# A change to a kernel

A Trainium2 kernel in raw Bass. Each change is traced through the code before it is run; then its result is given, and at the end why.

## The inputs

From the reference program:

~~~python
D_MODEL = 1024
BATCH = 1
SEQ = 256
DEPTH = 2
N_HEADS_A = 8
HEAD_DIM_A = 64
D_A = N_HEADS_A * HEAD_DIM_A
ATTN_PATTERNS = ((128, 1), (512, 4), (2048, 16))
ATTN_BLOCK = 128
NUM_BUCKETS = 32
MAX_DISTANCE = 2048
N_HEADS_M = 4
HEAD_DIM_M = 128
D_M = N_HEADS_M * HEAD_DIM_M
CONV_K = 4
MLSTM_CHUNK = 128
P_IN = 3 * D_A + 2 * D_M
D_FF = 2816
N_EXPERTS = 8
TOP_K = 2
D_FF_E = 3584
N_DENSE = (DEPTH + 1) // 2
N_MOE = DEPTH // 2
ALPHA = (2.0 * DEPTH) ** 0.25
BETA = (8.0 * DEPTH) ** -0.25
LN_EPS = 1e-5
CONV_CH = D_MODEL // 4
CONV_WIDTH = 31
MOBA_HEADS = 4
MOBA_HEAD_DIM = D_MODEL // 16
MOBA_WIDTH = MOBA_HEADS * MOBA_HEAD_DIM
MOBA_BLOCK = 256
MOBA_TOPK = 3
MOBA_Q_CHUNK = 64
GLA_HEADS = 4
GLA_WIDTH = D_MODEL // 2
GLA_DV = GLA_WIDTH // GLA_HEADS
GLA_DK = GLA_DV // 2
GLA_GATE_RANK = 16
GLA_TAU = 16.0
GLA_CHUNK = 32
MIX_WIDTH = CONV_CH + MOBA_WIDTH + GLA_WIDTH
FFN_CONV_WIDTH = 3
NORM_EPS = 1e-6
NEG_INF = -1e30
COL_A = 2 * CONV_CH
COL_B = 3 * MOBA_WIDTH
def setup_inputs(seed=0):
    out = dict(first_inputs(seed))
    for name, value in second_inputs(seed + 1).items():
        if name != "x":
            out[name + "_2"] = value
    return out
def setup_inputs(seed=0):
    import zlib
    import numpy as np
    out = dict(_drawn_inputs(seed))
    spreads = {}
    factors = {'b_gate': 8.0,
     'conv_b': 2.947,
     'm_norm_g': 6.485,
     'router_b': 7.921,
     'conv_b_2': 2.705,
     'conv_ln_b_2': 6.216,
     'gla_gate_b_2': 2.734,
     'ffn_conv_b_2': 3.057}
    for name, (base, spread) in spreads.items():
        noise = np.random.default_rng([zlib.crc32(name.encode()), seed]).standard_normal(out[name].shape)
        drawn = base * np.exp(spread * noise) if base else spread * noise
        out[name] = __import__('jax').numpy.asarray(drawn.astype(out[name].dtype))
    for name, factor in factors.items():
        out[name] = (out[name] * factor).astype(out[name].dtype)
    return out
~~~

## The kernel

This version passes the check below. Parts that the changes do not touch are left out, as marked.

~~~python
from contextlib import ExitStack
import numpy as np
import concourse.bass as bass
from concourse import mybir
ALU = mybir.AluOpType
ACT = mybir.ActivationFunctionType
F32 = mybir.dt.float32
F32R = mybir.dt.float32r
BF16 = mybir.dt.bfloat16
I32 = mybir.dt.int32
AX_X = mybir.AxisListType.X
P = 128
TT = 2
S = TT * P
D = 1024
KC = D // P
HALF = 512
NEG = -1e30
ALPHA = 4.0 ** 0.25
# ... lines 20 to 27 left out
D_FF = 2816
E_N, D_FF_E = 8, 3584
CW = 31
HB, HDB = 4, 64
GH, GDK, GDV = 4, 64, 128
# ... lines 33 to 38 left out
UW = KC * 256
STEP = 3
FFC = 256
MIX1_UNITS = 27
DENSE_STEPS = D_FF // FFC
MOE_STEPS = D_FF_E // FFC
LAYER1_UNITS = MIX1_UNITS + STEP * DENSE_STEPS
EXPERT_UNITS = STEP * MOE_STEPS
MIX2_UNITS = 15
LAYER2_UNITS = MIX2_UNITS + STEP * DENSE_STEPS
MOE_UNIT0 = LAYER1_UNITS + MIX1_UNITS
BLOCK2_UNIT0 = 2 * MIX1_UNITS + STEP * DENSE_STEPS + E_N * EXPERT_UNITS
# ... lines 51 to 63 left out
def constants():
    parts = {}
    def put(name, value):
# ... lines 67 to 95 left out
class Count:
    def __init__(self, const, terms=()):
        self.const, self.terms = const, tuple(terms)
    def __add__(self, n):
        if isinstance(n, Count):
            return Count(self.const + n.const, self.terms + n.terms)
        return Count(self.const + n, self.terms)
    def loop(self, register, step):
        return Count(self.const, self.terms + ((register, step),))
    def value(self, scale=1, plus=0):
        out = self.const * scale + plus
        for register, k in self.terms:
            out = register * (k * scale) + out
        return out
    def turns(self, ring):
        assert all(k % ring == 0 for _, k in self.terms)
        return Count(self.const // ring, [(r, k // ring) for r, k in self.terms])
# ... lines 113 to 120 left out
def spread(ap, axis, n):
    ap = ap.unsqueeze(axis)
    shape = list(ap.shape)
    shape[axis] = n
    return ap.to_broadcast(shape)
def build(nc, A, out):
    ctx = ExitStack()
    with ctx:
        def sb(name, shape, dt=F32, scope=None):
            return (scope or ctx).enter_context(nc.sbuf_tensor(name, shape, dt))
        S_ = Signals(nc, ctx)
# ... lines 132 to 144 left out
        zeros = sb("zeros", [32, HALF], BF16)
        stat = sb("stat", [P, 192])
        norm_gb = sb("norm_gb", [P, 2, D])
        K = {}
        def const_tile(name, group, scope=None):
# ... lines 150 to 156 left out
        ident, ones = K["ident"], K["ones"]
        with ExitStack() as b1:
            cst1 = const_tile("cst1", CONST1, b1)
            bias = sb("bias", [P, HA, S], scope=b1)
            with ExitStack() as m1:
# ... lines 162 to 192 left out
                with ExitStack() as s:
                    ga = sb("ga", [P, TT, FFC], scope=s)
                    gm = sb("gm", [P, TT, FFC], scope=s)
            relb = merged[0:BUCKETS, 0, :].rearrange("p (h m) -> p h m", h=HA)
            relrow = merged[0:BUCKETS, 1, 0:HA]
            with ExitStack() as s:
                sa = sb("sa", [P, 2, HALF], scope=s)
# ... lines 200 to 206 stand in the diff
                rb = sb("rb", [P, E_N], scope=s)
                lg = sb("lg", [P, TT, E_N], scope=s)
                cmp2 = sb("cmp2", [P, 2, E_N, E_N], scope=s)
                rt = sb("rt", [P, 6, TT, E_N], scope=s)
        with ExitStack() as b2:
# ... lines 212 to 246 left out
            with ExitStack() as s:
# ... lines 248 to 251 left out
                h2f = sb("h2f", [P, 2, HALF], scope=s)
                h2_hi = sb("h2_hi", [P, 2, 2, S], F32R, scope=s)
                h2_lo = sb("h2_lo", [P, 2, 2, S], F32R, scope=s)
# ... lines 255 to 261 stand in the diff
        def bank(b, *shape):
            n = int(np.prod(shape))
            v = ps[:, b:b + -(-n // HALF), :].rearrange("p b n -> p (b n)")[:, 0:n]
            if len(shape) == 2:
                v = v.rearrange("p (a b) -> p a b", a=shape[0])
# ... lines 267 to 272 stand in the diff
                slot = u.const % RAW
                sp.wait_ge(S_.lo_ready, u.value(plus=1))
                dst = raw[:, slot, 0:width].rearrange("p (k n) -> p k n", k=src.shape[1])
                sp.dma_start(dst, src).then_inc(raw_landed[slot], 16)
            def columns(w, c0, n):
                return w.rearrange("(k p) n -> p k n", p=P)[:, :, c0:c0 + n]
            def feed_forward(u, w13, w2, steps):
                hidden = steps * FFC
                def val(j):
                    return w13[:, 0:hidden].rearrange("(k p) (j n) -> p k j n", p=P, n=FFC)[:, :, j, :]
                def gat(j):
                    return w13[:, hidden:2 * hidden].rearrange("(k p) (j n) -> p k j n", p=P, n=FFC)[:, :, j, :]
                def down(j):
                    return w2.rearrange("(j c p) n -> p j c n", p=P, c=2)[:, j, :, :]
                load(u, val(0), UW)
                load(u + 1, gat(0), UW)
                pairs = (steps - 1) // 2
                with sp.Fori(0, pairs) as i:
                    for q in range(2):
                        at = (u + (2 + STEP * q)).loop(i, 2 * STEP)
                        load(at, val(i * 2 + (1 + q)), UW)
                        load(at + 1, gat(i * 2 + (1 + q)), UW)
                        load(at + 2, down(i * 2 + q), UW)
                for j in range(2 * pairs + 1, steps):
                    at = u + (2 + STEP * (j - 1))
                    load(at, val(j), UW)
                    load(at + 1, gat(j), UW)
                    load(at + 2, down(j - 1), UW)
                load(u + (STEP * steps - 1), down(steps - 1), UW)
            sp.dma_start(cst[:], A["const0"]).then_inc(S_.start_loaded, 16)
            sp.dma_start(cst1[:], A["const1"]).then_inc(S_.start_loaded, 16)
            sp.dma_start(cst_init[:], A["const3"]).then_inc(S_.start_loaded, 16)
            sp.dma_start(onehot_sb[:], A["onehot"]).then_inc(S_.start_loaded, 16)
            sp.dma_start(relrow, A["rel_bias"]).then_inc(S_.start_loaded, 16)
            sp.dma_start(x[:], A["x"][0].rearrange("(t p) d -> p t d", p=P)).then_inc(S_.start_loaded, 16)
            with sp.Fori(0, 2) as L:
# ... lines 309 to 318 left out
                for n, (c0, w) in enumerate(WO_UNITS):
                    load(u + (22 + n), columns(A["w_o"][L], c0, w), KC * w)
                with sp.If(L == 0):
                    feed_forward(Count(MIX1_UNITS), A["ffn_w13"][0], A["ffn_w2"][0], DENSE_STEPS)
                with sp.Else():
# ... lines 324 to 331 stand in the diff
                for n in range(4):
                    load(u + (11 + n), columns(A["w_out_2"][L], 256 * n, 256), UW)
                feed_forward(u + MIX2_UNITS, A["ffn_w_up_2"][L], A["ffn_w_down_2"][L], DENSE_STEPS)
            sp.wait_ge(S_.result_ready, 1)
            sp.dma_start(out[0].rearrange("(t p) d -> p t d", p=P), xn[:]).then_inc(S_.result_stored, 16)
            sp.wait_ge(S_.result_stored, 16)
        @block.gpsimd
        def _(pool):
# ... lines 340 to 349 left out
            def norm_params(g, b, before):
                pool.wait_ge(S_.xn_ready, before)
                pool.dma_start(norm_gb[:, 0, :], over(g, D)).then_inc(S_.norm_loaded, 16)
                if b is not None:
                    pool.dma_start(norm_gb[:, 1, :], over(b, D)).then_inc(S_.norm_loaded, 16)
            pool.wait_ge(S_.bias_done, 1)
            with pool.Fori(0, 2) as L:
# ... lines 357 to 365 left out
                pool.dma_start(norm_gb[:, 0, :], over(A["ln_g"][L, 0], D)).then_inc(S_.norm_loaded, 16)
                pool.dma_start(norm_gb[:, 1, :], over(A["ln_b"][L, 0], D)).then_inc(S_.norm_loaded, 16)
# ... lines 368 to 404 left out
        def _(pe):
            def unit_parts(u, k, n):
                pe.wait_ge(S_.lo_ready, u.value(plus=RAW + 1))
                slot = u.const % SPL
                return [w[:, slot, 0:k * n].rearrange("p (k n) -> p k n", k=k) for w in (w_hi, w_lo)]
            def product(out, lhs, rhs, first, last):
                pe.matmul(out, lhs[0], rhs[0], start=first, stop=False)
                pe.matmul(out, lhs[0], rhs[1], start=False, stop=False)
                return pe.matmul(out, lhs[1], rhs[0], start=False, stop=last)
# ... lines 414 to 439 left out
            def open_sums():
                for b in range(4):
                    pe.matmul(ps[:, b, :], zeros[:, 0:P], zeros[:], start=True, stop=False)
            def close_sums():
                for b in range(4):
                    m = pe.matmul(ps[:, b, :], zeros[:, 0:P], zeros[:], start=False, stop=True)
                m.then_inc(S_.sums_closed, 1)
            def feed_forward(u, steps, count, hh, hl, sig):
                def up(at, b):
                    project_T(at, b)
                def step_up(j, at, odd, dyn):
                    pe.wait_ge(sig["h_ready"], dyn.value(plus=1))
                    up(at, 4 + 2 * odd)
                    up(at + 1, 5 + 2 * odd)
                def down(at, odd, dyn):
                    pe.wait_ge(sig["h_lo_ready"], dyn.value(plus=1))
                    w = unit_parts(at, 2, D)
                    for c in range(2):
                        for t in range(TT):
                            for h in range(2):
                                m = pe_sum(ps[:, 2 * t + h, :], [v[:, odd, c, t * P:(t + 1) * P] for v in (hh, hl)],
                                           [v[:, c, h * HALF:(h + 1) * HALF] for v in w])
                    m.then_inc(S_.unit_used, 1)
                def pe_sum(o, lhs, rhs):
                    return product(o, lhs, rhs, False, False)
                step_up(0, u, 0, count)
                pairs = (steps - 1) // 2
                with pe.Fori(0, pairs) as i:
                    for q in range(2):
                        at = (u + (2 + STEP * q)).loop(i, 2 * STEP)
                        j = (count + (1 + q)).loop(i, 2)
                        step_up(None, at, (1 + q) % 2, j)
                        down(at + 2, q, j + -1)
                for j in range(2 * pairs + 1, steps):
                    at = u + (2 + STEP * (j - 1))
                    step_up(j, at, j % 2, count + j)
                    down(at + 2, (j - 1) % 2, count + (j - 1))
                down(u + (STEP * steps - 1), (steps - 1) % 2, count + (steps - 1))
# ... lines 478 to 506 left out
            def mixer1(L, u):
# ... lines 508 to 629 left out
                transpose_x(merged, L * 12 + 8)
                for n, (c0, w) in enumerate(WO_UNITS):
                    o = [ps[:, 2 * t + c0 // HALF, c0 % HALF:c0 % HALF + w] for t in range(TT)]
# ... lines 633 to 639 stand in the diff
                    for k in range(KC):
# ... lines 641 to 654 stand in the diff
                def bank_free(n):
                    if n >= 4:
                        pe.wait_ge(S_.proj2_out, L * 11 + (n - 3))
# ... lines 658 to 669 left out
                pe.transpose(ps[:, 7, 162:250], rows2[0:88, 2, :], ident[0:88, 0:88]).then_inc(S_.p2_cols_psum, 1)
# ... lines 671 to 766 left out
            pe.transpose(ps[:, 0, 0:P], ident, ident).then_inc(S_.unit_used, SPL)
            pe.wait_ge(S_.relb_ready, 1)
            for h in range(HA):
                m = pe.matmul(ps[:, h, 0:BUCKET_W], relb[:, h, :], onehot_sb[:], start=True, stop=True)
            m.then_inc(S_.bvec_psum, 1)
            pe.wait_ge(S_.bvec_ready, 1)
# ... lines 773 to 787 stand in the diff
        @block.scalar
        def _(act):
            def split(u, width=UW):
                act.wait_ge(raw_landed[u.const % RAW], u.turns(RAW).value(16, 16))
                act.wait_ge(S_.unit_used, u.value(plus=1))
                act.activation(w_hi[:, u.const % SPL, 0:width], raw[:, u.const % RAW, 0:width], ACT.Copy)\
                   .then_inc(S_.hi_ready, 1)
            def split_next(u):
                for n in range(AHEAD):
                    split(u + n)
            def used(u):
                act.wait_ge(S_.unit_used, u.value(plus=SPL + 1))
            def x_parts(count):
                for b in range(4):
                    act.wait_ge(S_.xT_psum, count + b + 1)
                    act.activation(xT_hi[:, 2 * b:2 * b + 2, :], bank(4 + b, 2, S), ACT.Copy).then_inc(S_.xT_hi_ready, 1)
            def y_parts(src, dst, psum, count, done):
                for b in range(2):
                    act.wait_ge(psum, count + b + 1)
                    act.activation(dst[:, 2 * b:2 * b + 2, :], bank(6 + b, 2, S), ACT.Copy).then_inc(done, 1)
# ... lines 808 to 810 left out
            def feed_forward(u, steps, count, hh, sig, gated):
                def step(j, at, odd, dyn, first):
                    if not first:
                        split(at + 1)
                        split(at + 2)
                    gated(at, odd, dyn)
                    split(at + (2 if first else 3))
                    act.wait_ge(sig["h_ready"], dyn.value(plus=3))
                    act.activation(hh[:, odd], sig["h"][:, odd].rearrange("p (c n) -> p c n", c=2), ACT.Copy)\
                       .then_inc(sig["h_hi_ready"], 1)
                step(0, u, 0, count, True)
                pairs = (steps - 1) // 2
                with act.Fori(0, pairs) as i:
                    for q in range(2):
                        step(None, (u + (2 + STEP * q)).loop(i, 2 * STEP), (1 + q) % 2, (count + (1 + q)).loop(i, 2), False)
                for j in range(2 * pairs + 1, steps):
                    step(j, u + (2 + STEP * (j - 1)), j % 2, count + j, False)
            def silu1(at, odd, dyn):
# ... lines 829 to 839 left out
            def mixer1(L, u):
# ... lines 841 to 886 left out
                act.activation(stat[:, 16:24], stat[:, 16:24], ACT.Ln, bias=1.0).then_inc(S_.f_ln, 1)
# ... lines 888 to 891 left out
                act.activation(stat[:, 80:96], stat[:, 80:96], ACT.Exp).then_inc(S_.dexp_ready, 1)
# ... lines 893 to 909 left out
                for n, (c0, w) in enumerate(WO_UNITS):
                    k = n + AHEAD
                    split(u + (22 + k), KC * WO_UNITS[k][1] if k < len(WO_UNITS) else UW)
                layer_norm_root(L * 3 + 2)
                x_parts(L * 12 + 8)
            def layer_norm_root(count):
                square_root(S_.sqrt_in, S_.sqrt_out, count, stat[:, 120:122])
# ... lines 917 to 925 stand in the diff
                def out(n):
                    split(u + (n + AHEAD))
                    used(u + n)
                out(0)
                act.activation(avT[:, :, CW - 1:], bank(0, 2, S), ACT.Copy).then_inc(S_.proj2_out, 1)
# ... lines 931 to 933 left out
                act.activation(cols2[:], ps[:, 7, 0:250], ACT.Copy).then_inc(S_.p2_cols_ready, 1)
                act.wait_ge(S_.g16_psum, L + 1)
                act.activation(gT[:], ps[0:16, 6, 0:S], ACT.Copy).then_inc(S_.g16_ready, 1)
                out(2)
                act.activation(qbT[:], bank(2, 2, S), ACT.Copy).then_inc(S_.proj2_out, 1)
                out(3)
                act.activation(kbT[:], bank(3, 2, S), ACT.Copy).then_inc(S_.proj2_out, 1)
                out(4)
                act.activation(vb[:], bank(0, TT, 256), ACT.Copy).then_inc(S_.proj2_out, 1)
                out(5)
                act.activation(qcT[:], bank(1, 2, S), ACT.Copy, scale=float(GDK) ** -0.5).then_inc(S_.proj2_out, 1)
                out(6)
                act.activation(kcT[:], bank(2, 2, S), ACT.Copy).then_inc(S_.proj2_out, 1)
                out(7)
                act.activation(vc[:, :, 0:256], bank(3, TT, 256), ACT.Copy).then_inc(S_.proj2_out, 1)
# ... lines 949 to 958 left out
                act.activation(vc[:, :, 256:512], bank(0, TT, 256), ACT.Copy).then_inc(S_.proj2_out, 1)
                out(9)
                act.activation(rT[:, 0:2, :], bank(1, 2, S), ACT.Silu).then_inc(S_.proj2_out, 1)
                out(10)
                act.activation(rT[:, 2:4, :], bank(2, 2, S), ACT.Silu).then_inc(S_.proj2_out, 1)
# ... lines 964 to 970 left out
                for h in range(HB):
# ... lines 972 to 974 left out
                    act.activation(pT2[:, h % 2], bank(6 + h % 2, 3, P), ACT.Copy).then_inc(S_.pT2_ready, 1)
                square_root(S_.sqrt2_in, S_.sqrt2_out, L * 5 + 2, stat[:, 112:120])
                act.wait_ge(S_.yb_psum, L + 1)
                act.activation(yA_hi[:, 2:4, :], bank(6, 2, S), ACT.Copy).then_inc(S_.yT2_hi_ready, 1)
                act.wait_ge(S_.kd_psum, L + 1)
                act.activation(kd[:].rearrange("p t c n -> p (t c n)"), ps[:, 0, :], ACT.Copy).then_inc(S_.kd_ready, 1)
# ... lines 981 to 989 left out
                act.activation(yA_hi[:, 0:2, :], cvT[:], ACT.Copy).then_inc(S_.yT2_hi_ready, 1)
                square_root(S_.sqrt2_in, S_.sqrt2_out, L * 5 + 4, rv[:])
                for q in range(2):
                    act.wait_ge(S_.oc_ready, L * 2 + (q + 1))
                    act.activation(yM_hi[:, 2 * q:2 * q + 2, :], oc[:, 2 * q:2 * q + 2, :], ACT.Copy).then_inc(S_.yT2_hi_ready, 1)
# ... lines 995 to 999 left out
            act.activation(stat[:, 0:1], ones[:, 0:1], ACT.Copy).then_inc(S_.hi_ready, RAW)
            act.wait_ge(S_.bvec_psum, 1)
            act.activation(bvec[:], ps[:, :, 0:BUCKET_W], ACT.Copy).then_inc(S_.bvec_ready, 1)
            for n in range(AHEAD):
                split(Count(n))
            with act.Fori(0, 2) as L:
                mixer1(L, Count(0).loop(L, LAYER1_UNITS))
                with act.If(L == 0):
                    feed_forward(Count(MIX1_UNITS), DENSE_STEPS, Count(0), hT_hi, F1, silu1)
# ... lines 1009 to 1021 stand in the diff
                with act.If(L == 0):
                    split_next(at + STEP * DENSE_STEPS)
                with act.Else():
                    act.nop()
            square_root(S_.sqrt2_in, S_.sqrt2_out, 11, stat[:, 120:122])
        @block.vector
        def _(dve):
            def split(u, width=UW):
                dve.wait_ge(S_.hi_ready, u.value(plus=RAW + 1))
                dve.tensor_tensor(w_lo[:, u.const % SPL, 0:width], raw[:, u.const % RAW, 0:width],
                                  w_hi[:, u.const % SPL, 0:width].bitcast(F32), ALU.subtract).then_inc(S_.lo_ready, 1)
            def split_next(u):
                for n in range(AHEAD):
                    split(u + n)
            def used(u):
                dve.wait_ge(S_.unit_used, u.value(plus=SPL + 1))
# ... lines 1038 to 1043 left out
            def y_parts(dst, hi, ready, count, done):
                for b in range(2):
                    dve.wait_ge(ready, count + b + 1)
                    dve.tensor_tensor(dst[:, 2 * b:2 * b + 2, :], bank(6 + b, 2, S), hi[:, 2 * b:2 * b + 2, :].bitcast(F32),
# ... lines 1048 to 1057 stand in the diff
                dve.drain()
                for t in range(TT):
                    dve.bn_aggr(col(146 + 2 * t, 2), col(122 + 12 * t, 12))
# ... lines 1061 to 1077 left out
            def rms_norm(count, norms, done):
# ... lines 1079 to 1082 left out
                dve.tensor_scalar(col(120, 2), col(120, 2), 1.0 / D, RMS_EPS, ALU.mult, ALU.add).then_inc(S_.sqrt2_in, 1)
# ... lines 1084 to 1090 left out
            def feed_forward(u, steps, count, hh, hl, sig, hidden):
                def step(at, odd, dyn, first):
                    if not first:
                        split(at + 1)
                        split(at + 2)
                    hidden(at, odd, dyn)
                    split(at + (2 if first else 3))
                    dve.wait_ge(sig["h_hi_ready"], dyn.value(plus=1))
                    dve.tensor_tensor(hl[:, odd], sig["h"][:, odd].rearrange("p (c n) -> p c n", c=2),
                                      hh[:, odd].bitcast(F32), ALU.subtract).then_inc(sig["h_lo_ready"], 1)
                step(u, 0, count, True)
                pairs = (steps - 1) // 2
                with dve.Fori(0, pairs) as i:
                    for q in range(2):
                        step((u + (2 + STEP * q)).loop(i, 2 * STEP), (1 + q) % 2, (count + (1 + q)).loop(i, 2), False)
                for j in range(2 * pairs + 1, steps):
                    step(u + (2 + STEP * (j - 1)), j % 2, count + j, False)
            def dense_hidden(at, odd, dyn):
# ... lines 1109 to 1124 stand in the diff
                return dve.tensor_tensor(sc, sc, spread(mx, 2, sc.shape[2]), ALU.subtract)
            def mixer1(L, u):
                dve.memset(xmT[:, :, 0:CONV_K - 1], 0.0)
# ... lines 1128 to 1130 left out
                for tile, heads, b, per, step in ((0, range(0, 8), 4, 4, 1), (1, range(0, 4), 6, 2, 2), (1, range(4, 8), 4, 2, 3)):
                    dve.wait_ge(S_.scores1, L * 3 + step)
# ... lines 1133 to 1158 left out
                for t, sc in enumerate((sc0, sc1)):
                    dve.wait_ge(S_.expd1, L * 2 + t + 1)
                    n = P * (t + 1)
                    dve.tensor_tensor(sc[:], sc[:], spread(K["wincount"][:, S - n:S], 1, HA), ALU.mult).then_inc(S_.prob1, 1)
# ... lines 1163 to 1257 left out
                dve.tensor_scalar(col(112, 8), col(112, 8), 1.0 / HDM, LN_EPS, ALU.mult, ALU.add).then_inc(S_.sqrt_in, 1)
# ... lines 1259 to 1267 left out
                def merge(c):
# ... lines 1269 to 1273 left out
                    dve.tensor_tensor(merged[:, :, c * FFC:(c + 1) * FFC], ga[:], gm[:], ALU.add).then_inc(S_.merged_ready, 1)
                    dve.drain()
                for m_, (kind, c) in enumerate(MERGE_UNITS):
                    split(u + (10 + m_ + AHEAD))
                    if kind in ("ga", "gm"):
                        used(u + (10 + m_))
                        i = kind == "gm"
                        dve.tensor_tensor((ga, gm)[i][:], bank(4 + gates % 4, TT, FFC),
                                          spread(bg[:, int(i), c * FFC:(c + 1) * FFC], 1, TT), ALU.add).then_inc(S_.gate_lin, 1)
# ... lines 1283 to 1287 left out
                    elif c and kind == "m":
                        used(u + (10 + m_))
                        merge(2)
                x_parts(L * 12 + 4)
                for n, (c0, w) in enumerate(WO_UNITS):
# ... lines 1293 to 1298 stand in the diff
                dve.wait_ge(S_.router_loaded, 32)
                dve.tensor_copy(rw_hi[:], rw_raw[:])
                dve.drain()
                dve.tensor_tensor(rw_lo[:], rw_raw[:], rw_hi[:].bitcast(F32), ALU.subtract).then_inc(S_.rw_split, 1)
# ... lines 1303 to 1305 left out
                for t in range(TT):
# ... lines 1307 to 1314 left out
                    dve.reduce_sum(rt[:, 1, t, :], cmp2[:, 0], AX_X)
                    dve.reduce_max(rt[:, 2, t, 0:1], lg[:, t, :], AX_X)
                    dve.drain()
# ... lines 1318 to 1323 stand in the diff
                dve.reduce_sum(col(100, 2), rt[:, 0], AX_X)
                dve.drain()
                dve.reciprocal(col(100, 2), col(100, 2))
# ... lines 1327 to 1338 stand in the diff
                x_parts(L * 8 + 24)
                for n in (0, 1):
                    split(u + (n + AHEAD))
# ... lines 1342 to 1437 left out
                for n in range(NCH - 1):
                    dve.wait_ge(S_.ds_psum, L * (NCH - 1) + (n + 1))
                    for c in range(2):
                        for half in range(2):
                            rows = slice(64 * half, 64 * half + 64)
                            add = bank(3 + n % 2, 2, S)[rows, c, half * GDV:(half + 1) * GDV]
# ... lines 1444 to 1489 left out
            def conv_ffn(L):
                def hidden(at, odd, dyn):
# ... lines 1492 to 1505 left out
                    dve.wait_ge(S_.ua_ready, dyn.value(plus=1))
                    columns(u_a, c_a[:, odd], 0).then_inc(S_.ca_ready, 1)
                    dve.wait_ge(S_.ug_ready, dyn.value(plus=1))
                    columns(u_g, c_g, 22)
                    dve.drain()
                    dve.wait_ge(S_.silu2_ready, dyn.value(plus=1))
# ... lines 1512 to 1515 left out
            dve.memset(stat[:, 1:2], 0.0).then_inc(S_.h1_ready, 2)
            dve.memset(stat[:, 2:3], 0.0).then_inc(S_.h2_ready, 2)
            dve.memset(stat[:, 3:4], 0.0).then_inc(S_.lo_ready, RAW)
            dve.wait_ge(S_.start_loaded, 96)
            dve.tensor_copy(relb, spread(relrow, 2, P)).then_inc(S_.relb_ready, 1)
            dve.wait_ge(S_.bias_loaded, 16 * HA)
            dve.tensor_tensor(bias[:], bias[:], spread(K["winmask"], 1, HA), ALU.add).then_inc(S_.bias_done, 1)
            dve.memset(stat[:, 4:5], 0.0).then_inc(S_.xn_ready, 1)
            for n in range(AHEAD):
                split(Count(n))
            with dve.Fori(0, 2) as L:
                mixer1(L, Count(0).loop(L, LAYER1_UNITS))
# ... lines 1528 to 1544 stand in the diff
                with dve.If(L == 0):
# ... lines 1546 to 1552 stand in the diff
            rms_norm(11, 80, S_.result_ready)
_OUTS = [((1, S, D), "float32")]
def kernel(**inputs):
# ... lines 1556 to 1562 left out
    A = {name: nc.dram_tensor(f"in_{name}", a.shape, mybir.dt.from_np(a.dtype), kind="ExternalInput").ap()
         for name, a in arrays.items()}
# ... lines 1565 to 1568 left out
~~~

## The check

Each version is built for the chip and then run in the instruction-level simulator with its race detector on. The run must end, and the outputs must be finite and agree with the reference within bounds. A version can fail by a data race, a semaphore race, a deadlock, NaN or inf, wrong values, a read of memory that it has not written, or a refusal by the build. The simulator fills memory that was never written with NaN and refuses most reads of bytes that still belong to an earlier tile.

## Change 1, to the kernel above

~~~diff
--- before.py
+++ after.py
@@ -200,7 +200,16 @@
                 hf = sb("hf", [P, 2, HALF], scope=s)
                 hT_hi = sb("hT_hi", [P, 2, 2, S], F32R, scope=s)
                 hT_lo = sb("hT_lo", [P, 2, 2, S], F32R, scope=s)
-                gateb = sb("gateb", [P, E_N, S], scope=s)
+                slot_of = sb("slot_of", [P, TT, 2 * E_N + 1], scope=s)
+                gate_of = sb("gate_of", [P, TT, 2 * E_N + 1], scope=s)
+                pick = sb("pick", [P, TT, P], scope=s)
+                pick_gate = sb("pick_gate", [P, TT, P], scope=s)
+                put = sb("put", [P, TT, P], scope=s)
+                xg_hi = sb("xg_hi", [P, KC, P], F32R, scope=s)
+                xg_lo = sb("xg_lo", [P, KC, P], F32R, scope=s)
+                eo = sb("eo", [P, D], scope=s)
+                y_sum = sb("y_sum", [P, TT, D], scope=s)
+                passes_sb = sb("passes_sb", [1, 1], I32, scope=s)
                 rw_raw = sb("rw_raw", [P, KC, E_N], scope=s)
                 rw_hi = sb("rw_hi", [P, KC, E_N], F32R, scope=s)
                 rw_lo = sb("rw_lo", [P, KC, E_N], F32R, scope=s)
@@ -255,7 +264,6 @@
         ps = ctx.enter_context(nc.psum_tensor("ps", [P, 8, HALF], F32))
         raw_landed = [ctx.enter_context(nc.semaphore(f"raw_landed{i}")) for i in range(RAW)]
         block = ctx.enter_context(nc.Block())
-        gcols = sa[:].rearrange("p b (e t n) -> p b e t n", e=2, t=TT)
         yb, qgT, kgT, kdT, sTm = vb, qcT, laT, cumT, dm
         F1 = {"h": hf, "h_ready": S_.h1_ready, "h_hi_ready": S_.h1_hi_ready, "h_lo_ready": S_.h1_lo_ready}
         F2 = {"h": h2f, "h_ready": S_.h2_ready, "h_hi_ready": S_.h2_hi_ready, "h_lo_ready": S_.h2_lo_ready}
@@ -267,6 +275,8 @@
             if len(shape) == 3:
                 v = v.rearrange("p (a b c) -> p a b c", a=shape[0], b=shape[1])
             return v
+        def block2_units(passes):
+            return Count(MOE_UNIT0, [(passes, E_N * EXPERT_UNITS)])
         @block.sync
         def _(sp):
             def load(u, src, width):
@@ -324,8 +334,16 @@
                     with sp.Fori(0, E_N) as e:
                         feed_forward(Count(MOE_UNIT0).loop(e, EXPERT_UNITS), A["exp_w13"][0][e], A["exp_w2"][0][e],
                                      MOE_STEPS)
+            sp.wait_ge(S_.passes_ready, 1)
+            passes = sp.value_load(passes_sb[0:1, 0:1], min_val=1, max_val=2)
+            with sp.If(passes == 2):
+                with sp.Fori(0, E_N) as e:
+                    feed_forward(Count(MOE_UNIT0 + E_N * EXPERT_UNITS).loop(e, EXPERT_UNITS), A["exp_w13"][0][e],
+                                 A["exp_w2"][0][e], MOE_STEPS)
+            with sp.Else():
+                sp.nop()
             with sp.Fori(0, 2) as L:
-                u = Count(BLOCK2_UNIT0).loop(L, LAYER2_UNITS)
+                u = block2_units(passes).loop(L, LAYER2_UNITS)
                 w_in = A["w_in_2"][L]
                 for n, c0 in enumerate(IN2_COLS):
                     load(u + n, columns(w_in, c0, 256), UW)
@@ -633,7 +651,6 @@
                     project_tok(u + (22 + n), o, x_chunks, w)
                 pe.wait_ge(S_.xn_ready, L * 2 + 2)
                 transpose_x(x, L * 12 + 12)
-                open_sums()
             def router():
                 pe.wait_ge(S_.rw_split, 1)
                 for t in range(TT):
@@ -641,14 +658,84 @@
                         m = product(ps[:, 4, 8 * t:8 * t + 8], [v[:, k, t * P:(t + 1) * P] for v in (xT_hi, xT_lo)],
                                     [v[:, k, :] for v in (rw_hi, rw_lo)], k == 0, k == KC - 1)
                 m.then_inc(S_.logits_psum, 1)
-                for q in range(4):
-                    pe.wait_ge(S_.gcols_ready, q + 1)
-                    for e in range(2):
+                pe.wait_ge(S_.chosen_ready, 1)
+                chosen = rt[:, 1]
+                pe.matmul(ps[:, 5, 0:8], K["before"], chosen[:, 0], start=True, stop=True)
+                pe.matmul(ps[:, 5, 8:16], K["before"], chosen[:, 1], start=True, stop=False)
+                pe.matmul(ps[:, 5, 8:16], ones, chosen[:, 0], start=False, stop=True)
+                pe.matmul(ps[:, 5, 16:24], ones, chosen[:, 0], start=True, stop=False)
+                pe.matmul(ps[:, 5, 16:24], ones, chosen[:, 1], start=False, stop=True).then_inc(S_.slots_psum, 1)
+            def experts(passes):
+                def dispatch(n):
+                    pe.wait_ge(S_.pick_ready, n.value(plus=1))
+                    pe.wait_ge(S_.y_added, n.value(plus=1))
+                    for k in range(KC):
                         for t in range(TT):
-                            m = pe.matmul(ps[:, 4 + q, e * S + t * P:e * S + (t + 1) * P], gcols[:, q % 2, e, t, :], ident,
+                            m = pe.matmul(bank(0, KC, P)[:, k, :], x[:, t, k * P:(k + 1) * P], pick[:, t, :],
+                                          start=t == 0, stop=t == TT - 1)
+                    m.then_inc(S_.xg_psum, 1)
+                def up(at, half):
+                    w = unit_parts(at, KC, FFC)
+                    for k in range(KC):
+                        m = product(ps[:, 6, half * FFC:(half + 1) * FFC], [v[:, k, :] for v in (xg_hi, xg_lo)],
+                                    [v[:, k, :] for v in w], k == 0, k == KC - 1)
+                    m.then_inc(S_.unit_used, 1)
+                def hidden_T(n):
+                    pe.wait_ge(S_.he_ready, n.value(plus=1))
+                    for c in range(2):
+                        m = pe.transpose(ps[:, 7, c * P:(c + 1) * P], hf[:, 0, c * P:(c + 1) * P], ident)
+                    m.then_inc(S_.heT_psum, 1)
+                def down(at, n):
+                    pe.wait_ge(S_.heT_lo_ready, n.value(plus=1))
+                    w = unit_parts(at, 2, D)
+                    for c in range(2):
+                        for h in range(2):
+                            m = product(ps[:, 4 + h, :], [v[:, 0, 0, c * P:(c + 1) * P] for v in (hT_hi, hT_lo)],
+                                        [v[:, c, h * HALF:(h + 1) * HALF] for v in w], False, False)
+                    m.then_inc(S_.unit_used, 1)
+                def step(at, n):
+                    pe.wait_ge(S_.silue_ready, n.value(plus=1))
+                    up(at, 0)
+                    hidden_T(n + -1)
+                    up(at + 1, 1)
+                dispatch(Count(0))
+                pe.wait_ge(S_.xg_lo_ready, 1)
+                with pe.Fori(0, passes * E_N) as e:
+                    item = Count(0).loop(e, 1)
+                    u, n = Count(MOE_UNIT0).loop(e, EXPERT_UNITS), Count(0).loop(e, MOE_STEPS)
+                    for t in range(TT):
+                        m = pe.transpose(ps[:, 7, S + t * P:S + (t + 1) * P], pick_gate[:, t, :], ident)
+                    m.then_inc(S_.put_psum, 1)
+                    pe.wait_ge(S_.xg_lo_ready, e + 1)
+                    for h in range(2):
+                        pe.matmul(ps[:, 4 + h, :], zeros[:, 0:P], zeros[:], start=True, stop=False)
+                    pe.wait_ge(S_.silue_ready, n.value(plus=1))
+                    up(u, 0)
+                    up(u + 1, 1)
+                    pairs = (MOE_STEPS - 1) // 2
+                    with pe.Fori(0, pairs) as i:
+                        for q in range(2):
+                            at = (u + (2 + STEP * q)).loop(i, 2 * STEP)
+                            j = (n + (1 + q)).loop(i, 2)
+                            step(at, j)
+                            down(at + 2, j + -1)
+                    assert 2 * pairs + 2 == MOE_STEPS
+                    at, j = u + (2 + STEP * 2 * pairs), n + (MOE_STEPS - 1)
+                    step(at, j)
+                    dispatch(item + 1)
+                    down(at + 2, j + -1)
+                    hidden_T(j)
+                    down(at + 3, j)
+                    for h in range(2):
+                        m = pe.matmul(ps[:, 4 + h, :], zeros[:, 0:P], zeros[:], start=False, stop=True)
+                    m.then_inc(S_.eo_psum, 1)
+                    pe.wait_ge(S_.eo_ready, e * 2 + 2)
+                    pe.wait_ge(S_.put_ready, e + 1)
+                    for t in range(TT):
+                        for h in range(2):
+                            m = pe.matmul(ps[:, 2 * t + h, :], put[:, t, :], eo[:, h * HALF:(h + 1) * HALF],
                                           start=True, stop=True)
-                    m.then_inc(S_.gateb_psum, 1)
-                pe.wait_ge(S_.gateb_ready, 4)
+                    m.then_inc(S_.y_psum, 1)
             def mixer2(L, u):
                 pe.wait_ge(S_.xn_ready, L * 2 + 6)
                 transpose_x(xn, L * 8 + 28)
@@ -773,15 +860,16 @@
             with pe.Fori(0, 2) as L:
                 mixer1(L, Count(0).loop(L, LAYER1_UNITS))
                 with pe.If(L == 0):
+                    open_sums()
                     feed_forward(Count(MIX1_UNITS), DENSE_STEPS, Count(0), hT_hi, hT_lo, F1)
+                    close_sums()
                 with pe.Else():
                     router()
-                    with pe.Fori(0, E_N) as e:
-                        feed_forward(Count(MOE_UNIT0).loop(e, EXPERT_UNITS), MOE_STEPS,
-                                     Count(DENSE_STEPS).loop(e, MOE_STEPS), hT_hi, hT_lo, F1)
-                close_sums()
+                    pe.wait_ge(S_.passes_ready, 1)
+                    experts(pe.value_load(passes_sb[0:1, 0:1], min_val=1, max_val=2))
+            passes = pe.value_load(passes_sb[0:1, 0:1], min_val=1, max_val=2)
             with pe.Fori(0, 2) as L:
-                u = Count(BLOCK2_UNIT0).loop(L, LAYER2_UNITS)
+                u = block2_units(passes).loop(L, LAYER2_UNITS)
                 mixer2(L, u)
                 feed_forward(u + MIX2_UNITS, DENSE_STEPS, Count(0).loop(L, DENSE_STEPS), h2_hi, h2_lo, F2)
                 close_sums()
@@ -917,9 +1005,42 @@
             def router():
                 act.wait_ge(S_.rexp_in, 1)
                 act.activation(rt[:, 0], rt[:, 0], ACT.Exp).then_inc(S_.rexp_out, 1)
-                for q in range(4):
-                    act.wait_ge(S_.gateb_psum, q + 1)
-                    act.activation(gateb[:, 2 * q:2 * q + 2, :], bank(4 + q, 2, S), ACT.Copy).then_inc(S_.gateb_ready, 1)
+            def experts(passes):
+                def tokens(n):
+                    act.wait_ge(S_.xg_psum, n.value(plus=1))
+                    act.activation(xg_hi[:], bank(0, KC, P), ACT.Copy).then_inc(S_.xg_hi_ready, 1)
+                def silu(at, odd):
+                    used(at)
+                    act.activation(sa[:, odd, 0:FFC], ps[:, 6, 0:FFC], ACT.Silu).then_inc(S_.silue_ready, 1)
+                def hidden_part(n):
+                    act.wait_ge(S_.heT_psum, n.value(plus=1))
+                    act.activation(hT_hi[:, 0, 0, :], ps[:, 7, 0:S], ACT.Copy).then_inc(S_.heT_hi_ready, 1)
+                def step(at, odd, n):
+                    split(at + 1)
+                    split(at + 2)
+                    silu(at, odd)
+                    hidden_part(n + -1)
+                    split(at + 3)
+                act.activation(stat[:, 5:6], ones[:, 0:1], ACT.Copy).then_inc(S_.silue_ready, 1)
+                tokens(Count(0))
+                with act.Fori(0, passes * E_N) as e:
+                    item = Count(0).loop(e, 1)
+                    u, n = Count(MOE_UNIT0).loop(e, EXPERT_UNITS), Count(0).loop(e, MOE_STEPS)
+                    act.wait_ge(S_.put_psum, e + 1)
+                    act.activation(put[:], bank(7, 4, P)[:, 2:4, :], ACT.Copy).then_inc(S_.put_ready, 1)
+                    silu(u, 0)
+                    split(u + 2)
+                    pairs = (MOE_STEPS - 1) // 2
+                    with act.Fori(0, pairs) as i:
+                        for q in range(2):
+                            step((u + (2 + STEP * q)).loop(i, 2 * STEP), (1 + q) % 2, (n + (1 + q)).loop(i, 2))
+                    at, j = u + (2 + STEP * 2 * pairs), n + (MOE_STEPS - 1)
+                    step(at, 1, j)
+                    tokens(item + 1)
+                    hidden_part(j)
+                    split_next(u + EXPERT_UNITS)
+                    act.wait_ge(S_.eo_psum, e + 1)
+                    act.activation(eo[:, 0:HALF], ps[:, 4, :], ACT.Copy).then_inc(S_.eo_ready, 1)
             def mixer2(L, u):
                 square_root(S_.sqrt2_in, S_.sqrt2_out, L * 5 + 1, stat[:, 120:122])
                 x_parts(L * 8 + 24)
@@ -1009,13 +1130,12 @@
                     split_next(Count(LAYER1_UNITS))
                 with act.Else():
                     router()
-                    with act.Fori(0, E_N) as e:
-                        at = Count(MOE_UNIT0).loop(e, EXPERT_UNITS)
-                        feed_forward(at, MOE_STEPS, Count(DENSE_STEPS).loop(e, MOE_STEPS), hT_hi, F1, silu1)
-                        split_next(at + EXPERT_UNITS)
+                    act.wait_ge(S_.passes_ready, 1)
+                    experts(act.value_load(passes_sb[0:1, 0:1], min_val=1, max_val=2))
                 square_root(S_.sqrt_in, S_.sqrt_out, L * 3 + 3, stat[:, 120:122])
+            passes = act.value_load(passes_sb[0:1, 0:1], min_val=1, max_val=2)
             with act.Fori(0, 2) as L:
-                u = Count(BLOCK2_UNIT0).loop(L, LAYER2_UNITS)
+                u = block2_units(passes).loop(L, LAYER2_UNITS)
                 mixer2(L, u)
                 at = u + MIX2_UNITS
                 feed_forward(at, DENSE_STEPS, Count(0).loop(L, DENSE_STEPS), h2_hi, F2, conv2)
@@ -1048,10 +1168,11 @@
                                       ALU.subtract).then_inc(done, 1)
             def col(a, n=1):
                 return stat[:, a:a + n]
+            def add_to_x():
+                for t in range(TT):
+                    dve.scalar_tensor_tensor(x[:, t, :], x[:, t, :], ALPHA, bank(2 * t, D), ALU.mult, ALU.add)
+                dve.drain()
             def layer_norm(count, norms):
-                for t in range(TT):
-                    dve.scalar_tensor_tensor(x[:, t, :], x[:, t, :], ALPHA, bank(2 * t, D), ALU.mult, ALU.add)
-                dve.drain()
                 for t in range(TT):
                     for h in range(2):
                         dve.bn_stats(col(122 + 12 * t + 6 * h, 6), x[:, t, h * HALF:(h + 1) * HALF])
@@ -1109,16 +1230,6 @@
                 dve.wait_ge(S_.silu1_ready, dyn.value(plus=1))
                 used(at + 1)
                 dve.tensor_tensor(hf[:, odd], sa[:, odd], ps[:, 5 + 2 * odd, :], ALU.mult).then_inc(S_.h1_ready, 1)
-            def expert_hidden(e):
-                def hidden(at, odd, dyn):
-                    dve.wait_ge(S_.silu1_ready, dyn.value(plus=1))
-                    used(at + 1)
-                    dve.tensor_tensor(hf[:, odd], sa[:, odd], ps[:, 5 + 2 * odd, :], ALU.mult)
-                    dve.drain()
-                    h = hf[:, odd].rearrange("p (c n) -> p c n", c=2)
-                    g = gateb[:, bass.ds(e, 1), :].rearrange("p o n -> p (o n)")
-                    dve.tensor_tensor(h, h, spread(g, 1, 2), ALU.mult).then_inc(S_.h1_ready, 1)
-                return hidden
             def less_max(sc, mx):
                 dve.reduce_max(mx, sc, AX_X)
                 dve.drain()
@@ -1293,6 +1404,7 @@
                     k = n + AHEAD
                     split(u + (22 + k), KC * WO_UNITS[k][1] if k < len(WO_UNITS) else UW)
                 used(u + (MIX1_UNITS - 1))
+                add_to_x()
                 layer_norm(L * 3 + 2, L * 64 + 32)
                 x_parts(L * 12 + 8)
             def router():
@@ -1318,6 +1430,7 @@
                     dve.tensor_scalar(rt[:, 1, t, :], rt[:, 1, t, :], 2.0, None, ALU.is_lt)
                     m = dve.tensor_scalar(rt[:, 0, t, :], lg[:, t, :], rt[:, 2, t, 0:1], None, ALU.subtract)
                 m.then_inc(S_.rexp_in, 1)
+                dve.memset(stat[:, 6:7], 0.0).then_inc(S_.chosen_ready, 1)
                 dve.wait_ge(S_.rexp_out, 1)
                 dve.tensor_tensor(rt[:, 0], rt[:, 0], rt[:, 1], ALU.mult)
                 dve.drain()
@@ -1327,12 +1440,74 @@
                 dve.drain()
                 dve.tensor_tensor(rt[:, 0], rt[:, 0], spread(col(100, 2), 2, E_N), ALU.mult)
                 dve.drain()
-                for q in range(4):
-                    if q >= 2:
-                        dve.wait_ge(S_.gateb_psum, q - 1)
-                    for e in range(2):
-                        m = dve.tensor_copy(gcols[:, q % 2, e], spread(rt[:, 0, :, 2 * q + e], 2, P))
-                    m.then_inc(S_.gcols_ready, 1)
+                for b in range(2):
+                    dve.tensor_copy(gate_of[:, :, b * E_N:(b + 1) * E_N], rt[:, 0])
+                dve.wait_ge(S_.slots_psum, 1)
+                dve.tensor_tensor(rt[:, 3], rt[:, 1], bank(5, TT, E_N), ALU.mult)
+                dve.tensor_scalar(rt[:, 4], rt[:, 1], 4.0 * S, -4.0 * S, ALU.mult, ALU.add)
+                dve.reduce_max(col(102), ps[:, 5, 16:24], AX_X)
+                dve.drain()
+                dve.tensor_tensor(slot_of[:, :, 0:E_N], rt[:, 3], rt[:, 4], ALU.add)
+                dve.tensor_scalar(passes_sb[:], stat[0:1, 102:103], float(P), 1.0, ALU.is_gt, ALU.add).then_inc(S_.passes_ready, 1)
+                dve.drain()
+                dve.tensor_scalar(slot_of[:, :, E_N:2 * E_N], slot_of[:, :, 0:E_N], float(P), None, ALU.subtract)
+                dve.memset(slot_of[:, :, 2 * E_N:], -1.0)
+                dve.memset(gate_of[:, :, 2 * E_N:], 0.0)
+                dve.tensor_scalar(y_sum[:], x[:], ALPHA, None, ALU.mult).then_inc(S_.y_added, 1)
+                dve.drain()
+            def experts(passes):
+                def tokens_of(n):
+                    at = n.value()
+                    for t in range(TT):
+                        s = slot_of[:, t, bass.ds(at, 1)]
+                        dve.tensor_scalar(pick[:, t, :], K["iota"], s, None, ALU.is_equal)
+                        m = dve.tensor_scalar(pick_gate[:, t, :], K["iota"], s, gate_of[:, t, bass.ds(at, 1)],
+                                              ALU.is_equal, ALU.mult)
+                    m.then_inc(S_.pick_ready, 1)
+                def tokens(n):
+                    dve.wait_ge(S_.xg_hi_ready, n.value(plus=1))
+                    dve.tensor_tensor(xg_lo[:], bank(0, KC, P), xg_hi[:].bitcast(F32), ALU.subtract).then_inc(S_.xg_lo_ready, 1)
+                def hidden(at, odd):
+                    used(at + 1)
+                    dve.tensor_tensor(hf[:, 0, 0:FFC], sa[:, odd, 0:FFC], ps[:, 6, FFC:2 * FFC], ALU.mult).then_inc(S_.he_ready, 1)
+                def hidden_part(n):
+                    dve.wait_ge(S_.heT_hi_ready, n.value(plus=1))
+                    dve.tensor_tensor(hT_lo[:, 0, 0, :], ps[:, 7, 0:S], hT_hi[:, 0, 0, :].bitcast(F32), ALU.subtract)\
+                       .then_inc(S_.heT_lo_ready, 1)
+                def step(at, odd, n):
+                    split(at + 1)
+                    split(at + 2)
+                    hidden_part(n + -1)
+                    split(at + 3)
+                    dve.wait_ge(S_.silue_ready, n.value(plus=2))
+                    hidden(at, odd)
+                tokens_of(Count(0))
+                tokens(Count(0))
+                with dve.Fori(0, passes * E_N) as e:
+                    item = Count(0).loop(e, 1)
+                    u, n = Count(MOE_UNIT0).loop(e, EXPERT_UNITS), Count(0).loop(e, MOE_STEPS)
+                    split(u + 2)
+                    dve.wait_ge(S_.silue_ready, n.value(plus=2))
+                    hidden(u, 0)
+                    dve.wait_ge(S_.put_psum, e + 1)
+                    tokens_of(item + 1)
+                    pairs = (MOE_STEPS - 1) // 2
+                    with dve.Fori(0, pairs) as i:
+                        for q in range(2):
+                            step((u + (2 + STEP * q)).loop(i, 2 * STEP), (1 + q) % 2, (n + (1 + q)).loop(i, 2))
+                    at, j = u + (2 + STEP * 2 * pairs), n + (MOE_STEPS - 1)
+                    step(at, 1, j)
+                    tokens(item + 1)
+                    hidden_part(j)
+                    split_next(u + EXPERT_UNITS)
+                    dve.wait_ge(S_.eo_psum, e + 1)
+                    dve.tensor_copy(eo[:, HALF:], ps[:, 5, :]).then_inc(S_.eo_ready, 1)
+                    dve.wait_ge(S_.y_psum, e + 1)
+                    dve.tensor_tensor(y_sum[:].rearrange("p t n -> p (t n)"), y_sum[:].rearrange("p t n -> p (t n)"),
+                                      bank(0, TT * D), ALU.add).then_inc(S_.y_added, 1)
+                dve.drain()
+                dve.tensor_copy(x[:], y_sum[:])
+                dve.drain()
             def mixer2(L, u):
                 rms_norm(L * 5 + 1, L * 32 + 16, S_.xn_ready)
                 dve.memset(avT[:, :, 0:CW - 1], 0.0)
@@ -1528,17 +1703,16 @@
                 with dve.If(L == 0):
                     feed_forward(Count(MIX1_UNITS), DENSE_STEPS, Count(0), hT_hi, hT_lo, F1, dense_hidden)
                     split_next(Count(LAYER1_UNITS))
+                    dve.wait_ge(S_.sums_closed, 1)
+                    add_to_x()
                 with dve.Else():
                     router()
-                    with dve.Fori(0, E_N) as e:
-                        at = Count(MOE_UNIT0).loop(e, EXPERT_UNITS)
-                        feed_forward(at, MOE_STEPS, Count(DENSE_STEPS).loop(e, MOE_STEPS), hT_hi, hT_lo, F1, expert_hidden(e))
-                        split_next(at + EXPERT_UNITS)
-                dve.wait_ge(S_.sums_closed, L + 1)
+                    experts(dve.value_load(passes_sb[0:1, 0:1], min_val=1, max_val=2))
                 layer_norm(L * 3 + 3, L * 64 + 64)
             dve.wait_ge(S_.const2_loaded, 16)
+            passes = dve.value_load(passes_sb[0:1, 0:1], min_val=1, max_val=2)
             with dve.Fori(0, 2) as L:
-                u = Count(BLOCK2_UNIT0).loop(L, LAYER2_UNITS)
+                u = block2_units(passes).loop(L, LAYER2_UNITS)
                 mixer2(L, u)
                 at = u + MIX2_UNITS
                 feed_forward(at, DENSE_STEPS, Count(0).loop(L, DENSE_STEPS), h2_hi, h2_lo, F2, conv_ffn(L))
@@ -1546,7 +1720,7 @@
                     split_next(at + STEP * DENSE_STEPS)
                 with dve.Else():
                     dve.nop()
-                dve.wait_ge(S_.sums_closed, L + 3)
+                dve.wait_ge(S_.sums_closed, L + 2)
                 for t in range(TT):
                     dve.tensor_tensor(x[:, t, :], x[:, t, :], bank(2 * t, D), ALU.add)
                 dve.drain()
~~~

### Trace

1. Hunks in order.
 - Buffers: `gateb` goes; `slot_of`, `gate_of` [P,2,17], `pick`, `pick_gate`, `put`, `xg_hi/lo`, `eo`, `y_sum` and `passes_sb` (int32) arrive. The `gcols` view goes.
 - `block2_units(passes)` replaces `BLOCK2_UNIT0`.
 - SP: waits on `passes_ready`, loads the register, and may stream the expert weights a second time.
 - PE: `open_sums` and `close_sums` are kept for L == 0. The router counts slots in bank 5. `experts` uses banks 0-1 (`dispatch`), 6 (up), 7 (transposes), 4-5 (down) and 0-3 (y).
 - ACT: `experts` handles `xg_hi`, `sa`, `hT_hi`, `put` and half of `eo`.
 - DVE: `add_to_x` is split off `layer_norm`. The router makes slots, gates, `passes_sb` and `y_sum`. `experts` adds `y_sum`. The block 2 `sums_closed` wait becomes L + 2.

2. Unit numbers. LAYER1_UNITS = 27 + 33 = 60, MOE_UNIT0 = 87, EXPERT_UNITS = 42, and 8 * 42 = 336. One pass gives 87 + 336 = 423, which equals the old BLOCK2_UNIT0; two passes give 759. SP's second stream begins at 423. The term 336 is divisible by 6, as are 60, 42 and 48, so ring slots that divide 6 keep their places. RAW and SPL are in left-out lines.

3. `sums_closed`. `close_sums` now runs once in block 1 (value 1) and then in block 2 (2, 3). DVE waits for 1, then for L + 2 = 2, 3. The counts agree. `add_to_x` ends with a drain before `bn_stats` reads x, as the old body did.

4. Router values. `rt[:, 4]` is 0 for a chosen expert and -1024 otherwise, so `slot_of` is the slot or a negative number. A drain or a wait stands before each dependent DVE read. At most 256 tokens reach an expert, so passes is 1 or 2. Index `item + 1` reaches 16 at most, the sentinel column of 17. With passes = 1, index 8 holds slot - 128, which is negative and picks nothing. Each VectorE instruction here has at most one PSUM tensor input, which the Trainium skill's PSUM page permits. `K["before"]`, `K["iota"]` and `Signals` are defined in left-out lines.

5. Unit order on PE in `experts`. MOE_STEPS = 14, pairs = 6. Step 0 uses u, u+1; j = 1 uses u+2, u+3, then down u+4; j = 13 uses u+38, u+39, down u+40, down u+41. SP loads the same order. ACT and DVE split u+2, then at+1 to at+3, ending at u+41, then the next expert's units. The counts match.

6. Is `hf[:, 0]` overwritten early? DVE `hidden` for j waits `used(at + 1)`, and PE issues `up(at + 1, 1)` after `hidden_T(n + -1)` has read hf. Matmuls complete in program order, so the earlier transpose is finished. `hT_hi` for j is written only after `hidden_T(j)`, which follows `down` of j-1. Both are ordered.

7. Bank 6. PE writes columns 0:256 in `up(at, 0)` and 256:512 in `up(at + 1, 1)`. ACT's `silu` waits only `used(at)` and reads columns 0:256. For step 0 of expert 0, PE issues `up(u, 0)` then `up(u + 1, 1)` with only the unit's `lo_ready` between. Is anything making PE wait for that ACT read before the second half? `silue_ready` is waited on before `up(u, 0)` only. The bytes are disjoint, but the bank and quadrants are the same; the Trainium skill's PSUM page calls two engines there at once a collision even at disjoint columns. This is a possible conflict whose meeting depends on timing and on whether the detector works by bank.

8. Bank 7. `put` transposes go to 256:512. ACT copies them before `silu(u, 0)`, whose `silue_ready` gates DVE's `he_ready`, which gates `hidden_T(0)`. That chain orders the two halves.

9. The `dispatch` waits, run by hand. `pe.wait_ge(S_.pick_ready, n.value(plus=1))` and `pe.wait_ge(S_.y_added, n.value(plus=1))`.
 - Before the loop, n = 0: both need 1. `tokens_of(Count(0))` gives `pick_ready` = 1, and the router's `y_sum` write gives `y_added` = 1. PE passes.
 - Expert e = 0: after step 13, PE calls `dispatch(item + 1)`. `item + 1` is Count(1, [(e, 1)]), so `value(plus=1)` = 1 + 1 + 0 = 2.
 - `pick_ready` reaches 2, because DVE runs `tokens_of(item + 1)` after `put_psum` >= 1.
 - `y_added` must be 2. Who raises it?

10. Increments of `y_added`: one in the router, and one per trip at the end of the DVE loop, on the `y_sum` addition after `dve.wait_ge(S_.y_psum, e + 1)`. The name is new, and the diff has no other increment. For e = 0 that needs `y_psum` >= 1, which PE raises only on the y matmuls, after `dispatch(item + 1)`, `down(at + 2, ...)`, `hidden_T(j)`, `down(at + 3, j)` and the eo waits.

11. Could DVE get there otherwise? In trip 0 DVE stops even earlier: `tokens(item + 1)` waits `xg_hi_ready` >= 2, which ACT raises only after `xg_psum` >= 2, the increment ending that same `dispatch`. So PE holds at `y_added` >= 2 with value 1, ACT at `xg_psum` >= 2 and DVE at `xg_hi_ready` >= 2. Within expert e the available value is e + 1 and the wait asks e + 2, so the cycle is closed in the first trip whatever `passes` is.

12. Remaining places. `passes_sb` lives in a block 1 scope, and PE reads it a second time after `experts`; whether a block 2 buffer covers those bytes rests on left-out lines. The `xg` and `eo` rewrites are ordered by `xg_psum` and `eo_psum`.

13. Weighing: the `y_added` wait in the first `dispatch(item + 1)` cannot be met on any schedule. The bank 6 overlap comes earlier in the run but depends on timing and detector granularity, so it ranks second. The forecast is a deadlock in the first expert.

Verdict before the run: it deadlocks (chance of passing: 3 in 100).

### Result

The version failed with a data race.

~~~text
PsumBankConflict: PSUM bank conflict (core 0): Activation READ(ps) and the earlier PE WRITE(ps) both use PSUM bank 6, partitions 0-31, and nothing orders them: the earlier instruction is PE instruction #4283 and engine Activation is only synchronized with PE instructions through #4264.
Prior Instruction I-3299 :  PE Matmult out=[dt.float32@ps_set+3328:[[4096, 128], [1, 256]]] in=[dt.float32r@w_hi_set+3584:[[6144, 128], [1, 256]], dt.float32r@xg_hi_set+768:[[1024, 128], [1, 128]]] start_tensor_calc=False stop_tensor_calc=False tile_size=(128, 128) tile_position=(0, 0) 
Current Instruction I-5624 : ACT Activation wait:S[unit_used]>=R[Activation_tmp_5621] out=[dt.float32@sa_set:[[1024, 128], [1, 256]]] in=[dt.float32@ps_set+3072:[[4096, 128], [1, 256]], 0, 1, 0] func=ActivationFunctionType.Silu  update:S[silue_ready]++1
~~~

## Trying a fix

Step 7 found it: PE #4283 writes bank 6 at offset 3328 (`up(u + 1, 1)`) while Activation, synchronized through #4264, reads offset 3072. DVE's `hidden` read shares that bank with the next `up(at, 0)`. The halves need separate banks; bank 3 is idle until `y`.

~~~diff
--- before.py
+++ after.py
@@ -146,4 +146,5 @@
         stat = sb("stat", [P, 192])
         norm_gb = sb("norm_gb", [P, 2, D])
+        passes_sb = sb("passes_sb", [1, 1], I32)
         K = {}
         def const_tile(name, group, scope=None):
@@ -210,5 +211,4 @@
                 eo = sb("eo", [P, D], scope=s)
                 y_sum = sb("y_sum", [P, TT, D], scope=s)
-                passes_sb = sb("passes_sb", [1, 1], I32, scope=s)
                 rw_raw = sb("rw_raw", [P, KC, E_N], scope=s)
                 rw_hi = sb("rw_hi", [P, KC, E_N], F32R, scope=s)
@@ -669,5 +669,4 @@
                 def dispatch(n):
                     pe.wait_ge(S_.pick_ready, n.value(plus=1))
-                    pe.wait_ge(S_.y_added, n.value(plus=1))
                     for k in range(KC):
                         for t in range(TT):
@@ -678,5 +677,5 @@
                     w = unit_parts(at, KC, FFC)
                     for k in range(KC):
-                        m = product(ps[:, 6, half * FFC:(half + 1) * FFC], [v[:, k, :] for v in (xg_hi, xg_lo)],
+                        m = product(ps[:, (6, 3)[half], 0:FFC], [v[:, k, :] for v in (xg_hi, xg_lo)],
                                     [v[:, k, :] for v in w], k == 0, k == KC - 1)
                     m.then_inc(S_.unit_used, 1)
@@ -708,4 +707,5 @@
                     m.then_inc(S_.put_psum, 1)
                     pe.wait_ge(S_.xg_lo_ready, e + 1)
+                    pe.wait_ge(S_.y_added, e + 1)
                     for h in range(2):
                         pe.matmul(ps[:, 4 + h, :], zeros[:, 0:P], zeros[:], start=True, stop=False)
@@ -1470,5 +1470,5 @@
                 def hidden(at, odd):
                     used(at + 1)
-                    dve.tensor_tensor(hf[:, 0, 0:FFC], sa[:, odd, 0:FFC], ps[:, 6, FFC:2 * FFC], ALU.mult).then_inc(S_.he_ready, 1)
+                    dve.tensor_tensor(hf[:, 0, 0:FFC], sa[:, odd, 0:FFC], ps[:, 3, 0:FFC], ALU.mult).then_inc(S_.he_ready, 1)
                 def hidden_part(n):
                     dve.wait_ge(S_.heT_hi_ready, n.value(plus=1))
~~~

`silue_ready` now guards bank 6, and `he_ready` in `hidden_T` guards bank 3. Waiting for `y_added` at e + 1 before `up` protects bank 3 from the previous `y` read; it also replaces the e + 2 wait of steps 9 to 11, which would deadlock next. `passes_sb` outlives block 1, closing step 12's likely overlap at the price of a little block 2 space. Left-out aliases and later numeric faults remain the risks; a pass is somewhat more likely than not. Chance of passing: 66 in 100.

The patched version passed the check.

The pass confirms the patch as a whole, on the simulator; the patched version was not run on a chip. It cures the fault: each half has its own bank. The halves did not strictly need separate banks: waits that put each read before the next write to the shared bank would also have ordered them. The `y_added` wait stands before `up(u, 0)`, which touches only bank 6, so the overlap of that half with DVE's previous y addition is given up. Moving `passes_sb` rests on a guess at left-out lines; no run shows that it was needed.

## Why change 1 failed

The deciding rule is in the message and in the Trainium skill's PSUM page: two engines that access one bank and quadrant at the same time collide, even at disjoint columns, so something must order them. The last matmul of `up(u, 0)` releases the `Silu` read, and PE's next wait, for `lo_ready`, does not depend on it. The replaced path kept the halves apart, in banks `4 + 2 * odd` and `5 + 2 * odd`. A chip is at risk too: where the two meet, a TensorE write against a ScalarE read raises the error, and the read mostly gets wrong data.

The trace in hindsight. Step 7 reached the fault, then weakened it to one "whose meeting depends on timing and on whether the detector works by bank"; step 13 ranked it second for that. A race detector needs only missing order, and this is step 0, before the first `dispatch(item + 1)`, so the race was met first.

Step 7 also missed a second pair: DVE's `hidden` reads `ps[:, 6, FFC:2 * FFC]`, while the next step's `up(at, 0)` writes bank 6 before `hidden_T` waits on `he_ready`. The move to bank 3 removes this too.

Steps 9 to 11 hold by the code: the first `dispatch(item + 1)` needs `y_added` 2 with only 1 available. The failing run stopped earlier, so that deadlock was not seen. The patched version asks `e + 1` before `up(u, 0)` instead, a count that is there without the trip's own y sums, so it lacks the cycle.

To carry over. When two halves of a result share a PSUM bank and quadrant, check that something orders one engine's read of the first half against the other engine's write of the second, whichever comes first, since disjoint columns do not help. Rank an unordered pair that the run reaches early ahead of a deadlock that it can only reach later.
